# A change to a kernel

A Trainium2 kernel in raw Bass. Each change is traced through the code before it is run; then its result is given, and at the end why.

## The inputs

From the reference program:

~~~python
D_MODEL = 1024
BATCH = 1
SEQ = 1024
DEPTH = 1
DEC_BATCH = 8
DEC_SEQ = 4
PAST_LEN = 8192
PAGE_SIZE = 128
MIX_WIDTH = D_MODEL
POOL_WIDTH = MIX_WIDTH // 2
CONV_WIDTH = MIX_WIDTH - POOL_WIDTH
POOL_WINDOWS = (2, 4, 8, 16)
N_POOL_GROUPS = len(POOL_WINDOWS)
POOL_GROUP = POOL_WIDTH // N_POOL_GROUPS
POOL_STATE = max(POOL_WINDOWS) - 1
CONV_KERNEL = 31
CONV_STATE = CONV_KERNEL - 1
N_IN = POOL_WIDTH + 2 * CONV_WIDTH
PEER_HEADS = 8
PEER_KEY_DIM = 256
PEER_HALF = PEER_KEY_DIM // 2
N_KEYS = 128
N_EXPERTS = N_KEYS * N_KEYS
PEER_TOPK = 16
PEER_BLOCK = 128
N_MOD = 6
EPS = 1e-6
kernel_name = 'hybrid_pool_conformer_peer_adaln_step'
_drawn_inputs = setup_inputs
def setup_inputs(seed: int = 0) -> dict:
    key = jax.random.key(seed)
    ks = jax.random.split(key, 24)
    f32 = jnp.float32
    nrm = lambda k, shp, s: (jax.random.normal(k, shp, f32) * s).astype(f32)
    D = D_MODEL
    return {
        'x_prompt': nrm(ks[0], (BATCH, SEQ, D), 1.0),
        'x_sample': nrm(ks[1], (DEC_BATCH, DEC_SEQ, D), 1.0),
        'state_pool': nrm(ks[2], (DEPTH, DEC_BATCH, POOL_STATE, POOL_WIDTH), 1.0),
        'state_conv': nrm(ks[3], (DEPTH, DEC_BATCH, CONV_STATE, CONV_WIDTH), 0.5),
        'c_prompt': nrm(ks[4], (BATCH, D), 1.0),
        'c_sample': nrm(ks[5], (DEC_BATCH, D), 1.0),
        'w_ada': nrm(ks[6], (DEPTH, D, N_MOD * D), 0.5 * D ** -0.5),
        'b_ada': nrm(ks[7], (DEPTH, N_MOD * D), 0.02),
        'g_norm1': 1.0 + nrm(ks[8], (DEPTH, D), 0.05),
        'g_norm2': 1.0 + nrm(ks[9], (DEPTH, D), 0.05),
        'w_in': nrm(ks[10], (DEPTH, D, N_IN), D ** -0.5),
        'b_in': nrm(ks[11], (DEPTH, N_IN), 0.02),
        'w_pool': nrm(ks[12], (DEPTH, N_POOL_GROUPS, POOL_GROUP, POOL_GROUP), POOL_GROUP ** -0.5),
        'pool_scale': 1.0 + nrm(ks[13], (DEPTH, POOL_WIDTH), 0.1),
        'conv_w': nrm(ks[14], (DEPTH, CONV_KERNEL, 1, CONV_WIDTH), CONV_KERNEL ** -0.5),
        'conv_b': nrm(ks[15], (DEPTH, CONV_WIDTH), 0.02),
        'ln_g': 1.0 + nrm(ks[16], (DEPTH, CONV_WIDTH), 0.05),
        'ln_b': nrm(ks[17], (DEPTH, CONV_WIDTH), 0.02),
        'w_out': nrm(ks[18], (DEPTH, MIX_WIDTH, D), MIX_WIDTH ** -0.5),
        'b_out': nrm(ks[19], (DEPTH, D), 0.02),
        'w_query': nrm(ks[20], (DEPTH, D, PEER_HEADS * PEER_KEY_DIM), D ** -0.5),
        'sub_keys': nrm(ks[21], (DEPTH, PEER_HEADS, 2, N_KEYS, PEER_HALF), PEER_HALF ** -0.5),
        'u_table': nrm(ks[22], (DEPTH, N_EXPERTS, D), D ** -0.5),
        'v_table': nrm(ks[23], (DEPTH, N_EXPERTS, D), PEER_HEADS ** -0.5),
        'g_final': 1.0 + nrm(jax.random.fold_in(key, 99), (D,), 0.05),
    }
def setup_inputs(seed=0):
    import zlib
    import numpy as np
    out = dict(_drawn_inputs(seed))
    spreads = {}
    factors = {'g_norm2': 4.178,
     'b_in': 2.816,
     'pool_scale': 2.735,
     'conv_b': 8.0,
     'ln_g': 6.482,
     'ln_b': 21.447,
     'b_out': 6.887}
    for name, (base, spread) in spreads.items():
        noise = np.random.default_rng([zlib.crc32(name.encode()), seed]).standard_normal(out[name].shape)
        drawn = base * np.exp(spread * noise) if base else spread * noise
        out[name] = __import__('jax').numpy.asarray(drawn.astype(out[name].dtype))
    for name, factor in factors.items():
        out[name] = (out[name] * factor).astype(out[name].dtype)
    return out
~~~

## The kernel

This version passes the check below. Parts that the changes do not touch are left out, as marked.

~~~python
from contextlib import ExitStack
import concourse.bass as bass
from concourse import mybir
F32 = mybir.dt.float32
U32 = mybir.dt.uint32
ALU = mybir.AluOpType
ACT = mybir.ActivationFunctionType
AX = mybir.AxisListType.X
P = 128
D = 1024
KC = D // P
T = 1024
NB = T // P
NS = 8
TS = 4
S = NS * TS
NT = T + S
NR = 1 + NS
G = 4
WIN = [2, 4, 8, 16]
PS = 15
CK = 31
CS = CK - 1
GW = G * P
EPS = 1e-6
H = 8
K = 16
NKEY = 128
HALF = 512
CH = 4
NCH = P // CH
NSG = S // 4
PARTS = 4
PK = H * K // PARTS
PIECES = 6
NU = 6
NV = 6
RING = 5
LAST = NB - 1
SB = NB
GROUPS = [[0], [1], [2, 3], [4, 5], [6, 7, SB]]
NG = len(GROUPS)
GROUP_OF = {b: g for g, bs in enumerate(GROUPS) for b in bs}
SPAN = [None, (0, NCH - 1), (NCH - 1, 2 * NCH - 1), (2 * NCH - 1, 4 * NCH - 2), (4 * NCH - 1, 6 * NCH - 2)]
MAXP = 2 * P
MAXN = MAXP + S
W_IN, W_OUT, W_Q = (2, 1, 0), (0, 1), (0, 1, 2, 3)
TILES = [("ada", n) for n in range(4)] + [("in", 0, m) for m in range(3)] + [("ada", n) for n in range(4, 10)]
TILES += [("out", 0, h) for h in range(2)] + [("q", 0, q) for q in range(PARTS)] + [("ada", 10), ("ada", 11)]
FIRST = len(TILES)
for g_ in range(1, NG):
    TILES += [("in", g_, m) for m in range(3)] + [("out", g_, h) for h in range(2)] + [("q", g_, q) for q in range(PARTS)]
TILE_NO = {t: i for i, t in enumerate(TILES)}
PLACE = [i % 3 if i < FIRST else (i - FIRST) % 2 for i in range(len(TILES))]
NTH = [sum(1 for j in range(i) if PLACE[j] == PLACE[i]) for i in range(len(TILES))]
BEFORE = [max([j for j in range(i) if PLACE[j] == PLACE[i]], default=None) for i in range(len(TILES))]
def rows(b):
    return P if b < NB else S
TOPS = [(part, b) for bs in GROUPS for part in range(PARTS) for b in bs if b != SB] + [(part, SB) for part in range(PARTS)]
TOP_NO = {x: i for i, x in enumerate(TOPS)}
def query_no(part, b):
    return TOP_NO[part, b]
def query_steps(todo, samples=False):
    def query(part, b):
        out = [("q", part, b, i) for i in range(2)] if b != SB else []
        if samples and b == LAST:
            out.append(("qs", part))
        return out
    out = query(*todo[0]) + [("s", *todo[0]), ("gap", 1)]
    for i, x in enumerate(todo):
        more, was = todo[i + 1:i + 2], todo[i - 1:i]
        out += [st for m in more for st in query(*m)] + [("top", *x, 0)] + [("s", *m) for m in more]
        out += [("exp", *w) for w in was] + [("top", *x, 1), ("top", *x, 2)] + [("nrm", *w) for w in was]
        out += [("turn", w[1]) for w in was if w[0] == PARTS - 1] + [("top", *x, 3), ("top", *x, 4), ("top", *x, 5)]
    return out + [("gap", 1), ("exp", *todo[-1]), ("gap", 1), ("nrm", *todo[-1]), ("turn", todo[-1][1])]
def mixer_steps(g):
    bs = GROUPS[g]
    out = [("state",), ("gap", 1)] if SB in bs else []
    for b in bs:
        out += [("xn", b), ("gap", 2), ("x", b)]
    out += [("gap", 2)] if SB in bs else []
    out += [("in", g, m, c) for m in range(3) for c in range(G)]
    out += [("conv", g, c, i) for c in range(G) for i in range(4)]
    out += [("pool", g, c, 0) for c in range(G)] + [("pool", g, G - 1, 1)]
    out += [("mean", g), ("gap", 2), ("var", g), ("gap", 1), ("silu", g), ("gap", 1)]
    a = bs[0]
    mix = {b: [("out", b, i) for i in range(4)] for b in bs}
    out += mix[a] + [("gap", 2), ("norm", a)]
    for b in bs[1:]:
        if b != SB:
            out += mix[b] + [("turn2", a)] + (mix[SB] if SB in bs else []) + [("gap", 2), ("norm", b), ("gap", 3), ("turn2", b)]
        else:
            out += [("gap", 3), ("norm", b)]
    if len(bs) == 1 or SB in bs:
        out += [("gap", 3), ("turn2", bs[-1])]
    return out
COST = {"state": 4, "xn": 3, "x": 2, "mean": 2, "var": 2, "silu": 2, "out": 4.5, "norm": 4, "turn2": 2, "q": 0.3, "qs": 2, "s": 0.8,
        "top": 2.4, "nrm": 0.5, "turn": 0.3, "state_out": 2}
COST_BLOCK = {"in": 1.7, "conv": 1.9, "pool": 1.4}
def lay_out():
    slots = [[] for _ in range((NB + 1) * NCH)]
    def cost(i):
        if i[0] in COST_BLOCK:
            return COST_BLOCK[i[0]] * sum(rows(b) for b in GROUPS[i[1]]) / P
        return COST.get(i[0], 0)
    def spread(items, s0, s1):
        left, gaps, at, last = sum(cost(i) for i in items), sum(i[1] for i in items if i[0] == "gap"), float(s0), s0
        for i in items:
            if i[0] == "gap":
                gaps -= i[1]
                at = max(at, last + i[1])
                continue
            if i[0] == "norm" and int(at) % NCH >= NCH - 9:
                at = float(int(at) + NCH - int(at) % NCH)
            last = int(at)
            slots[last].append(i)
# ... lines 117 to 120 left out
    for part in range(1, PARTS):
        first += [("top", part, 0, 0), ("exp", part - 1, 0), ("top", part, 0, 1), ("top", part, 0, 2), ("nrm", part - 1, 0)]
        first += [("top", part, 0, i) for i in range(3, PIECES)]
    spread(first + [("gap", 1), ("exp", PARTS - 1, 0), ("gap", 1), ("nrm", PARTS - 1, 0), ("turn", 0)], 0, 18)
    for g in range(1, NG):
        steps = mixer_steps(g) + [("gap", 1)] + query_steps([(part, b) for part in range(PARTS) for b in GROUPS[g] if b != SB], SB in GROUPS[g])
        spread(steps, *SPAN[g])
    end = SPAN[-1][1]
    spread(query_steps([(part, SB) for part in range(PARTS)]) + [("gap", 1)] + [("state_out", s) for s in range(4)], end, min(end + 2 * NCH - 8, NB * NCH - 4))
    return slots
def build(nc, x_prompt, x_sample, state_pool, state_conv, c_prompt, c_sample, w_ada, b_ada, g_norm1, g_norm2,
          w_in, b_in, w_pool, pool_scale, conv_w, conv_b, ln_g, ln_b, w_out, b_out, w_query, sub_keys,
          u_table, v_table, g_final, y_prompt, y_sample, pool_prompt, conv_prompt, pool_sample, conv_sample):
    x1_dram = nc.dram_tensor("x1_scratch", [NT, D], F32, kind="Internal").ap()
    h2_dram = nc.dram_tensor("h2_scratch", [NB + 1, P, D], F32, kind="Internal").ap()
    mod_dram = nc.dram_tensor("mod_scratch", [12, P, P], F32, kind="Internal").ap()
    with ExitStack() as ctx:
        def sb(name, shape, dt=F32):
            return ctx.enter_context(nc.sbuf_tensor(name, shape, dt))
        def sem(name):
            return ctx.enter_context(nc.semaphore(name))
        ps = [ctx.enter_context(nc.psum_tensor(f"bank{i}", [P, HALF], F32)) for i in range(8)]
        acc = ps[0:2]
        PAIR = ((2, 3), (4, 5))
        PROJ = (4, 5, 2, 3)
# ... lines 146 to 154 left out
        cw = sb("cw", [P, CK, G])
        modt = sb("modt", [P, 2, KC, NR])
        keyt = sb("keyt", [P, 2 * H, NKEY])
        wpn = sb("wpn", [P, G, P])
# ... lines 159 to 162 left out
        gfin = sb("gfin", [P, D])
        wring = sb("wring", [P, 2, KC, HALF])
        hbuf = sb("hbuf", [P, 2464])
        h1t = hbuf[:, 0:KC * MAXN].rearrange("p (k n) -> p k n", k=KC)
        sq, rs = h1t[:, 0:G], h1t[:, G]
        bout = hbuf[0:1, (G + 1) * MAXN:(G + 1) * MAXN + D]
        mixt = sb("mixt", [P, 2 * G, MAXN])
        mflat = mixt[:, :, :].rearrange("p k n -> p (k n)")
        h2t = [hbuf[:, i * D:(i + 1) * D].rearrange("p (k t) -> p k t", k=KC) for i in range(2)]
        h2t.append(mflat[:, 0:KC * S].rearrange("p (k t) -> p k t", k=KC))
        qts = mflat[:, D:D + 4 * PARTS * S].rearrange("p (q a t) -> p q a t", q=PARTS, a=4)
        st_out = hbuf[0:S, 0:4 * GW].rearrange("p (s n) -> p s n", s=4)
# ... lines 175 to 210 left out
        XB, XW = 24, 280
# ... lines 212 to 215 left out
        third = v_ring[:, 0:4, :].rearrange("p a (b n) -> p (a b) n", n=HALF)
        ct = y[:, 0:KC * S].rearrange("p (k r) -> p k r", k=KC)
        modst = y[:, KC * S:KC * S + 2 * P].rearrange("p (n c) -> p n c", n=2)
        places = [wring[:, 0], wring[:, 1], third]
        krow = v_ring[:, 4:6, :].rearrange("p a (b k) -> p (a b) k", k=P)
# ... lines 221 to 224 left out
        def diag_at(g, c, j):
            d = c * CK + j
            if g == 0:
                d %= 56
                return diag0[:, d] if d < 48 else dring[:, d - 48]
            return dring[:, d % 8]
        NQ = 8
        DIAGS0 = 56
        def batch_no(g, c, q):
            return (g * G + c) * NQ + q
        def batch_freed(g, c, q):
            if g == 0:
                first = c * CK + q * 4
                last = min(first + 4, (c + 1) * CK) - 1
                if last < DIAGS0:
                    return 0
                return (last - DIAGS0) // CK * NQ + (last - DIAGS0) % CK // 4 + 1
            first = c * CK + q * 4
            last = min(first + 4, (c + 1) * CK) - 1
            if last < 8:
                return g * G * NQ
            return batch_no(g, (last - 8) // CK, (last - 8) % CK // 4) + 1
# ... lines 247 to 273 left out
            sem(n) for n in ("q_ps", "qt_ready", "qs_ps", "qs_ready", "s_ps", "s_taken", "s_used", "top_ready", "exp_ready", "found"))
        eidt_ps, eidt_ready, fold_ready = sem("eidt_ps"), sem("eidt_ready"), sem("fold_ready")
        u_free, v_free, gel_ready, act_ready, act_ps, act_taken, x_ready, acc_free, fin_ss, fin_std, y_ready = (
            sem(n) for n in ("u_free", "v_free", "gel_ready", "act_ready", "act_ps", "act_taken", "x_ready", "acc_free", "fin_ss", "fin_std", "y_ready"))
        steps = lay_out()
        DVE_LAG = 1
        SPREAD_AT = (0, 1, 10, 18)
        norm_phase = {0: -1}
        for s_, todo in enumerate(steps):
            for step in todo:
                if step[0] == "norm":
                    norm_phase[step[1]] = (s_ + DVE_LAG) // NCH
        normed = [sum(1 for b in norm_phase if norm_phase[b] <= p) for p in range(NB + 1)]
        turned = [sum(1 for s_ in range((p + 1) * NCH) for step in steps[s_] if step[0] == "turn") for p in range(NB + 1)]
        def s_at(part, b):
            return s_sb[:, query_no(part, b) % 2] if b else s0[:, part]
        def norm_tile(b):
            return h2[:, (norm_phase[b] + 1) % 2]
        def cols(b):
            i = GROUPS[GROUP_OF[b]].index(b)
            return i * P, rows(b)
        def pair(b):
            return PAIR[GROUPS[GROUP_OF[b]].index(b) % 2]
        def prompt_cols(g):
            return P * sum(1 for b in GROUPS[g] if b < NB)
        def all_cols(g):
            return sum(rows(b) for b in GROUPS[g])
        def tile_used(i):
            t = TILES[i]
            if t[0] == "ada":
                return mod_ps, t[1] + 1
            if t[0] == "in":
                return proj_ps, 3 * G * t[1] + G * (t[2] + 1)
            b = GROUPS[t[1]][-1]
            if t[0] == "out":
                return mix_ps, b + 1
            return (qs_ps, t[2] + 1) if b == SB else (q_ps, query_no(t[2], b) + 1)
        XUSE = []
        for bs in GROUPS:
            XUSE += ([("state", 0), ("state", 1)] if SB in bs else []) + [("x", b) for b in bs] + [("x1", b) for b in bs]
            XUSE += [("fold", SB)] if SB in bs else []
        XNO = {use: i for i, use in enumerate(XUSE)}
        XDMAS = [1 if use[0] != "fold" else 4 for use in XUSE]
        transfers = [[] for _ in range((NB + 1) * NCH)]
        for s_, todo in enumerate(steps):
            for step in todo:
# ... lines 320 to 328 left out
                elif kind == "out" and step[2] == 3:
                    b, g = step[1], GROUP_OF[step[1]]
                    transfers[s_ + 1].append(("x1", b))
                    if b == LAST:
                        transfers[s_ + 1].append(("gt1",))
                    if b == SB:
                        transfers[s_ + 1].append(("xr", XNO["fold", SB]))
                    if b == GROUPS[g][-1]:
                        done = [("out", g, h) for h in range(2)]
                elif kind == "norm":
# ... lines 339 to 342 left out
                    if b < NB and XUSE[XNO["x1", b] + 2][0] != "fold":
                        transfers[s_ + 2].append(("xr", XNO["x1", b] + 2))
                elif kind == "q" and step[3] == 1 and step[2] == GROUPS[GROUP_OF[step[2]]][-1]:
                    done = [("q", GROUP_OF[step[2]], step[1])]
                elif kind == "qs":
                    done = [("q", GROUP_OF[SB], step[1])]
                elif kind == "state_out":
                    transfers[s_ + 1].append(("state", step[1]))
                transfers[s_] += [("tile", TILE_NO[t] + 2) for t in done if TILE_NO[t] + 2 < len(TILES)]
        def xr_at(*use):
            return xr[:, XNO[use] % 2]
        def xr_wait(eng, *use):
            i = XNO[use]
            eng.wait_ge(xr_in[i % 2], 16 * sum(XDMAS[i % 2:i + 1:2]))
        block = ctx.enter_context(nc.Block())
        @block.sync
        def _(sp):
            def tile(i):
                if BEFORE[i] is not None:
                    sp.wait_ge(*tile_used(BEFORE[i]))
                kind = TILES[i][0]
                if kind == "ada":
                    src = w_ada[0, :, TILES[i][1] * HALF:(TILES[i][1] + 1) * HALF]
                elif kind == "in":
                    m = W_IN[TILES[i][2]]
                    src = w_in[0, :, m * GW:(m + 1) * GW]
                elif kind == "out":
                    src = w_out[0, :, TILES[i][2] * HALF:(TILES[i][2] + 1) * HALF]
                else:
                    src = w_query[0, :, TILES[i][2] * HALF:(TILES[i][2] + 1) * HALF]
                sp.dma_start(places[PLACE[i]], src.rearrange("(k p) n -> p k n", p=P)).then_inc(w_at[PLACE[i]], 16)
            def mod_store(n):
                sp.wait_ge(mod_taken, n + 1)
                sp.dma_start(mod_dram[n], modst[:, n % 2]).then_inc(mod_stored[n % 2], 16)
            def mod_row(out, n, r, count, ready):
                src = mod_dram[2 * n:2 * n + 2].rearrange("n (j q) c -> q n j c", q=S)[r]
                sp.dma_start(out.rearrange("p (n j c) -> p n j c", n=2, j=4), src.unsqueeze(0).broadcast_to([count, 2, 4, P])).then_inc(ready, 16)
            def mod_wait(n):
                for i in range(2):
                    sp.wait_ge(mod_stored[i], 16 * (n - 1))
# ... lines 383 to 406 left out
            def bout_load(g):
                sp.wait_ge(proj_ps, 3 * G * (g + 1))
                sp.dma_start(bout, b_out).then_inc(bout_in, 16)
            def x1_store(b):
                sp.wait_ge(x1_ready, b + 1)
                if b >= 2:
                    sp.wait_ge(x1_stored[b % 2], 16 * (b // 2))
                sp.dma_start(x1_dram[b * P:b * P + rows(b), :], xr_at("x1", b)[0:rows(b)]).then_inc(x1_stored[b % 2], 16)
            def h2_store(b):
                sp.wait_ge(h2_ready, b + 1)
                if b >= 2:
                    sp.wait_ge(h2_stored[b % 2], 16 * (b // 2))
                sp.dma_start(h2_dram[b], norm_tile(b)).then_inc(h2_stored[b % 2], 16)
            def h2_load(p):
                n = normed[p - 1]
                sp.wait_ge(h2_ps, n)
                for i in range(2):
                    sp.wait_ge(h2_stored[i], 16 * ((n + 1 - i) // 2))
                if p >= 2:
                    sp.wait_ge(u_free, P * (p - 1))
                sp.dma_start(h2[:, p % 2], h2_dram[p]).then_inc(h2_in, 16)
            def y_load(b):
                sp.wait_ge(x1_stored[b % 2], 16 * (b // 2 + 1))
                sp.dma_start(y[:, :], x1_dram[b * P:(b + 1) * P, :]).then_inc(y_in, 16)
            def y_store(b):
                sp.wait_ge(y_ready, b + 1)
                sp.dma_start(y_prompt[0, b * P:(b + 1) * P, :], y[:, :]).then_inc(y_stored, 16)
                sp.wait_ge(y_stored, (b + 1) * 16)
            def sample_gt1():
                sp.wait_ge(x1_ready, NB)
                for r in range(NS):
                    mod_row(gt1[r * TS:(r + 1) * TS, :], 2, 1 + r, TS, gt1_in)
            def sample_mod2():
                sp.wait_ge(h2_ready, NB)
                for q in range(4):
                    for r in range(NS):
                        p0 = q * S + r * TS
                        for a, n in ((S2, 3), (A2, 4)):
                            mod_row(mod2[p0:p0 + TS, a], n, 1 + r, TS, mod2_in)
            def state_store(s):
                sp.wait_ge(st_ready, s + 1)
                if s == 0:
                    sp.dma_start(pool_prompt[0, 0], st_out[0:PS, 0]).then_inc(st_stored, 16)
                elif s == 1:
                    sp.dma_start(conv_prompt[0, 0], st_out[0:CS, 1]).then_inc(st_stored, 16)
                else:
                    for b in range(NS):
                        if s == 2:
                            sp.dma_start(pool_sample[0, b, PS - TS:PS, :], st_out[b * TS:(b + 1) * TS, 2]).then_inc(st_stored, 16)
                        else:
                            sp.dma_start(conv_sample[0, b, CS - TS:CS, :], st_out[b * TS:(b + 1) * TS, 3]).then_inc(st_stored, 16)
# ... lines 458 to 538 left out
        def _(pool):
# ... lines 540 to 564 left out
            def u_fetch(b, k):
                n = b * P + k
                if k % PK == 0:
                    if b < NB:
                        pool.wait_ge(found, query_no(k // PK, b) + 1)
                    else:
                        pool.wait_ge(fold_ready, 1)
                if n >= NU:
                    pool.wait_ge(u_free, n - NU + 1)
                col = eid[:, b % RING, k:k + 1] if b < NB else eids[:, k:k + 1]
                pool.indirect_dma_start(u_ring[:, n % NU], None, u_table[0], bass.IndirectOffsetOnAxis(ap=col, axis=0)
                                        ).then_inc(u_in[n % NU], 16)
            def v_fetch(b, i):
                n = b * P + i
                if i == 0:
                    pool.wait_ge(eidt_ready, b + 1)
                if n == 0:
                    pool.wait_ge(mod_ps, 12)
                if n >= NV:
                    pool.wait_ge(v_free, n - NV + 1)
                t = S * (i % 4) + i // 4 if b < NB else i
                pool.indirect_dma_start(v_ring[:, n % NV], None, v_table[0],
                                        bass.IndirectOffsetOnAxis(ap=eidt[:, b % RING, t:t + 1], axis=0)
                                        ).then_inc(v_in[n % NV], 16)
            for p in range(NB + 1):
                for c in range(NCH):
                    for j in range(CH):
                        if p < NB or c < NSG:
                            u_fetch(p, c * CH + j)
                    for j in range(CH):
                        if p:
                            v_fetch(p - 1, c * CH + j)
                    if p == 0 and c == NCH // 2:
                        pool.wait_ge(mod_taken, 12)
                        pool.memset(act_x[:, :, :, :], 0.0)
# ... lines 600 to 603 left out
        def _(act):
            act.wait_ge(c_in, 32)
            act.activation(csil, csil, ACT.Silu).then_inc(csil_ready, 1)
            def diagonals(g, c, q):
                n = batch_freed(g, c, q)
                if n:
                    act.wait_ge(diag_used, n)
                for j in range(4 * q, min(4 * q + 4, CK)):
                    last = act.activation(diag_at(g, c, j), ident[:, :], ACT.Copy, scale=cw[:, j, c:c + 1])
                last.then_inc(diag_ready, 1)
            def x_root(b):
                act.wait_ge(xss, b + 1)
                n = rows(b)
                act.activation(sst[0:n, b % 2, 1:2], sst[0:n, b % 2, 0:1], ACT.Sqrt, bias=eps_c[0:n, :], scale=1.0 / D).then_inc(xstd, 1)
            def x_columns(b):
                act.wait_ge(xt_ps, b + 1)
                t0, n = cols(b)
                for k in range(KC):
                    if b < NB:
                        last = act.activation(h1t[:, k, t0:t0 + n], ps[pair(b)[k // 4]][:, k % 4 * P:(k % 4 + 1) * P], ACT.Identity,
                                              bias=modt[:, 0, k, 0:1], scale=modt[:, 1, k, 0:1])
                if b == SB:
                    last = act.activation(h1t[:, :, t0:t0 + S], ps[pair(b)[0]][:, 0:KC * S].rearrange("p (k t) -> p k t", k=KC), ACT.Copy)
                last.then_inc(xt_taken, 1)
            def projected(g, m, c):
# ... lines 629 to 642 left out
            def convolved(g, c):
                act.wait_ge(diag_used, batch_no(g, c, NQ - 1) + 1)
                np = prompt_cols(g)
                last = act.activation(mixt[:, G + c, 0:np], ps[2 + c % 2][:, 0:np], ACT.Identity, bias=cb[:, c:c + 1])
                if all_cols(g) > np:
                    last = act.activation(mixt[:, G + c, np:np + S], ps[7][:, c * S:(c + 1) * S], ACT.Identity, bias=cb[:, c:c + 1])
                last.then_inc(conv_taken, 1)
            def pooled(g, c):
                act.wait_ge(pool_ps, g * G + c + 1)
                np = prompt_cols(g)
                lo = 16 if g == 0 else 0
                last = act.activation(mixt[:, c, lo:np], ps[4 + c % 2][:, lo:np], ACT.Copy, scale=psc[:, c:c + 1])
                if all_cols(g) > np:
                    last = act.activation(mixt[:, c, np:np + S], ps[7][:, P + c * S:P + (c + 1) * S], ACT.Copy, scale=psc[:, c:c + 1])
                last.then_inc(pool_taken, 1)
            def squares(g):
                act.wait_ge(xc_ready, g + 1)
                act.activation(sq[:, :, 0:all_cols(g)], mixt[:, G:2 * G, 0:all_cols(g)], ACT.Square).then_inc(sq_ready, 1)
            def ln_root(g):
                act.wait_ge(var_ps, g + 1)
                act.activation(rs[:, 0:all_cols(g)], ps[5][:, 0:all_cols(g)], ACT.Sqrt, bias=eps_c[:, :]).then_inc(lnstd_ready, 1)
            def swish(g):
                act.wait_ge(yn_ready, g + 1)
                for c in range(G):
                    m = mixt[:, G + c, 0:all_cols(g)]
                    last = act.activation(m, m, ACT.Silu, bias=lb[:, c:c + 1], scale=lg[:, c:c + 1])
                last.then_inc(cm_ready, 1)
            def h2_root(b):
                act.wait_ge(ss_done, b + 1)
                act.activation(st[:, 1:2], st[:, 0:1], ACT.Sqrt, bias=eps_c[:, :], scale=1.0 / D).then_inc(std_done, 1)
            def h2_columns(b):
                act.wait_ge(h2_ps, b + 1)
                i = GROUPS[GROUP_OF[b]].index(b)
                for h in range(2 if b < NB else 0):
                    last = act.activation(h2t[i][:, 4 * h:4 * h + 4, :], ps[pair(b)[h]][:, :].rearrange("p (a t) -> p a t", a=4), ACT.Copy)
                if b == SB:
                    last = act.activation(h2t[i], ps[pair(b)[0]][:, 0:KC * S].rearrange("p (k t) -> p k t", k=KC), ACT.Copy)
                last.then_inc(h2t_ready, 1)
            def query(part, b):
                i = query_no(part, b)
                act.wait_ge(q_ps, i + 1)
                if i:
                    act.wait_ge(s_ps, i)
                act.activation(qt[:, :, :], ps[4 + i % 2][:, :].rearrange("p (a t) -> p a t", a=4), ACT.Copy).then_inc(qt_ready, 1)
            def sample_query(part):
                act.wait_ge(qs_ps, part + 1)
                act.activation(qts[:, part], ps[2][:, 0:4 * S].rearrange("p (a t) -> p a t", a=4), ACT.Copy).then_inc(qs_ready, 1)
            def take_scores(part, b):
                i = query_no(part, b)
                act.wait_ge(s_ps, i + 1)
                if i >= PARTS + 2:
                    act.wait_ge(s_used, i - 1)
                act.activation(s_at(part, b), ps[7][:, :].rearrange("p (a m) -> p a m", a=4), ACT.Copy).then_inc(s_taken, 1)
            def softmax(part, b):
                act.wait_ge(top_ready, query_no(part, b) + 1)
                g = gate[:, b % RING, 2 * part:2 * part + 2, :]
                act.activation(g, g, ACT.Exp).then_inc(exp_ready, 1)
            def state_rows(s):
                act.wait_ge(st_ps, s + 1)
                n = (PS, CS, S, S)[s]
                act.activation(st_out[0:n, s], ps[2 + s % 2][0:n, :], ACT.Copy).then_inc(st_ready, 1)
            def gelu(b, part):
                act.wait_ge(u_free, b * P + (part + 1) * PK)
                g = dot[:, b % 2, part * PK:(part + 1) * PK]
                act.activation(g, g, ACT.Gelu).then_inc(gel_ready, 1)
            def take_weights(b):
                act.wait_ge(act_ps, b + 1)
                if b:
                    act.wait_ge(x_ready, 4 * b)
                act.activation(actt[:, :], ps[6][:, P:2 * P], ACT.Copy).then_inc(act_taken, 1)
            def spread(b, i):
                act.wait_ge(act_taken, b + 1)
# ... lines 715 to 723 left out
                spots = act_x[:, i % 2, :, XB:XB + 8 * S].rearrange("p j (r c) -> p j r c", c=S)[:, :, :, 0]
                act.activation(spots, src, ACT.Copy).then_inc(x_ready, 1)
            def fin_root(b):
                act.wait_ge(fin_ss, b + 1)
                act.activation(st[:, 3:4], st[:, 2:3], ACT.Sqrt, bias=eps_c[:, :], scale=1.0 / D).then_inc(fin_std, 1)
            act.wait_ge(key_ps, 1)
            for i in range(4):
                last = act.activation(keyt[:, 4 * i:4 * i + 4, :], ps[2 + i][:, :].rearrange("p (a m) -> p a m", a=4), ACT.Copy)
            last.then_inc(key_ready, 1)
            x_root(0)
            act.wait_ge(wp_in, 16)
            for c, w in enumerate(WIN):
                act.activation(wpw[:, c, :], wpn[:, c, :], ACT.Copy, scale=1.0 / w)
            act.drain()
            act.activation(wpn[:, :, :], wpn[:, :, :], ACT.Copy, scale=-1.0).then_inc(wp_ready, 1)
            act.wait_ge(par_ready, 1)
            ahead = [(c, q) for c in range(G) for q in range(NQ)]
# ... lines 741 to 766 left out
            for p in range(NB + 1):
                for c in range(NCH):
                    if p and c == 0:
                        take_weights(p - 1)
                    if p and c in SPREAD_AT:
                        spread(p - 1, SPREAD_AT.index(c))
                    if c == 0 and p > 1:
                        fin_root(p - 2)
                    if p < NB and c % 8 == 7:
                        gelu(p, c // 8)
                    if p == NB and c == NSG - 1:
                        gelu(NB, 0)
                    for step in steps[p * NCH + c]:
                        kind = step[0]
                        if kind == "xn":
# ... lines 782 to 819 left out
        def _(dve):
# ... lines 821 to 833 left out
            def norm_x(b):
                n = rows(b)
                x, s = xr_at("x", b)[0:n], sst[0:n, b % 2]
                xr_wait(dve, "x", b)
                dve.tensor_tensor_reduce(scratch[0:n, :], x, x, 1.0, 0.0, ALU.mult, ALU.add, s[:, 0:1]).then_inc(xss, 1)
                dve.wait_ge(xstd, b + 1)
                dve.reciprocal(s[:, 2:3], s[:, 1:2])
                dve.drain()
                dve.tensor_scalar(x, x, s[:, 2:3], None, ALU.mult).then_inc(xn_ready, 1)
            def halo(g):
                n = prompt_cols(g - 1)
                dve.wait_ge(diag_used, batch_no(g, 0, 0))
                dve.wait_ge(pool_ps, g * G)
                dve.tensor_copy(zc[:, :, 0:CS], zc[:, :, n:n + CS])
                dve.tensor_copy(zp[:, :, 0:PS], zp[:, :, n:n + PS])
                dve.drain().then_inc(head_ready, 1)
            def sample_columns():
                t0, n = cols(SB)
                dve.wait_ge(xt_taken, SB + 1)
                shape = [P, KC, NS, TS]
                hs = h1t[:, :, t0:t0 + n].rearrange("p k (b t) -> p k b t", b=NS)
                dve.tensor_tensor(hs, hs, modt[:, 1, :, 1:NR].unsqueeze(3).broadcast_to(shape), ALU.mult)
                dve.drain()
                dve.tensor_tensor(hs, hs, modt[:, 0, :, 1:NR].unsqueeze(3).broadcast_to(shape), ALU.add).then_inc(xs_ready, 1)
            def states():
                dve.wait_ge(zs_ps, 1)
                for c in range(G):
                    n = NS * PS
                    dve.tensor_copy(zps[:, c, :, 0:PS], ps[2][:, c * n:(c + 1) * n].rearrange("p (b s) -> p b s", s=PS))
                    for h in range(2):
                        last = dve.tensor_copy(zcs[:, c, h * 4:h * 4 + 4, 0:CS], ps[3 + h][:, c * n:(c + 1) * n].rearrange("p (b s) -> p b s", s=CS))
                last.then_inc(zs_ready, 1)
            def glu(g, c):
                np, bank = prompt_cols(g), ps[PROJ[c]]
                dve.wait_ge(proj_ps, 3 * G * g + G + c + 1)
                dve.wait_ge(sig_ready, g * G + c + 1)
                last = dve.scalar_tensor_tensor(out=zc[:, c, CS:CS + np], in0=bank[:, 0:np], scalar=bi[:, 4 + c:5 + c],
                                                in1=mixt[:, G + c, 0:np], op0=ALU.add, op1=ALU.mult)
                if SB in GROUPS[g]:
                    last = dve.scalar_tensor_tensor(out=zcs[:, c, :, CS:CS + TS], in0=bank[:, np:np + S].rearrange("p (b t) -> p b t", b=NS),
                                                    scalar=bi[:, 4 + c:5 + c],
                                                    in1=mixt[:, G + c, np:np + S].rearrange("p (b t) -> p b t", b=NS),
                                                    op0=ALU.add, op1=ALU.mult)
                last.then_inc(glu_done, 1)
            def edge():
                dve.wait_ge(pool_ps, G)
                a = ps[7][:, 256:320].rearrange("p (g t) -> p g t", g=G)
                z = ps[7][:, 320:384].rearrange("p (g t) -> p g t", g=G)
                m = mixt[:, 0:G, 0:16]
                dve.tensor_tensor(m, a, inv[:, :, :], ALU.mult)
                dve.drain()
                dve.tensor_tensor(m, m, z, ALU.add)
                dve.drain()
                dve.tensor_tensor(m, m, psc.unsqueeze(2).broadcast_to([P, G, 16]), ALU.mult).then_inc(edge_ready, 1)
            def centre(g):
                n = all_cols(g)
                dve.wait_ge(mean_ps, g + 1)
                m = mixt[:, G:2 * G, 0:n]
                dve.tensor_tensor(m, m, ps[4][:, 0:n].unsqueeze(1).broadcast_to([P, G, n]), ALU.subtract).then_inc(xc_ready, 1)
            def scale(g):
                n = all_cols(g)
                dve.wait_ge(lnstd_ready, g + 1)
                dve.reciprocal(rs[:, 0:n], rs[:, 0:n])
                dve.drain()
                m = mixt[:, G:2 * G, 0:n]
                dve.tensor_tensor(m, m, rs[:, 0:n].unsqueeze(1).broadcast_to([P, G, n]), ALU.mult).then_inc(yn_ready, 1)
# ... lines 900 to 929 left out
            def top16(vals, idx, src, rep):
                dve.max(vals[:, 0:8], src)
                dve.drain()
                dve.match_replace(rep, vals[:, 0:8], src, -3.0e38)
                dve.max_index(idx[:, 0:8], vals[:, 0:8], src)
                dve.drain()
                dve.max(vals[:, 8:16], rep)
                dve.drain()
                dve.max_index(idx[:, 8:16], vals[:, 8:16], rep)
                dve.drain()
            def key_top(part, b, i):
                top16(sv[:, i], si[:, i], s_at(part, b)[:, i], s_rep)
            def pair_top(j):
                dve.tensor_tensor(comb.rearrange("p (a b) -> p a b", a=K), sv[:, 2 * j].unsqueeze(2).broadcast_to([P, K, K]),
                                  sv[:, 2 * j + 1].unsqueeze(1).broadcast_to([P, K, K]), ALU.add)
                dve.drain()
                top16(fv[:, j], fpos[:, j], comb, comb_rep)
            def key_numbers(a):
                shape = [P, 2, K, K]
                dve.tensor_tensor(hot[:, :, :, :], fhalff[:, :, a * K:(a + 1) * K].unsqueeze(3).broadcast_to(shape),
                                  iota[:, :].unsqueeze(1).unsqueeze(1).broadcast_to(shape), ALU.is_equal)
                dve.drain()
                dve.tensor_tensor(hot[:, :, :, :], hot[:, :, :, :], sif[:, a:4:2, :].unsqueeze(2).broadcast_to(shape), ALU.mult)
                dve.drain()
                dve.tensor_reduce(keyno[:, a], hot[:, :, :, :], AX, ALU.add)
                dve.drain()
# ... lines 956 to 987 left out
            def normalise(part, b):
                g = gate[:, b % RING, 2 * part:2 * part + 2, :]
                dve.wait_ge(exp_ready, query_no(part, b) + 1)
                dve.tensor_reduce(fsum[:, 0:2], g, AX, ALU.add)
                dve.drain()
                dve.reciprocal(fsum[:, 0:2], fsum[:, 0:2])
                dve.drain()
                dve.tensor_tensor(g, g, fsum[:, 0:2].unsqueeze(2).broadcast_to([P, 2, K]), ALU.mult)
                dve.drain()
            def transposed_numbers(b):
                dve.wait_ge(eidt_ps, b + 1)
                n = rows(b)
                dve.tensor_copy(eidt[:, b % RING, 0:n], ps[6][:, 0:n]).then_inc(eidt_ready, 1)
            def new_states():
                dve.wait_ge(qs_ps, PARTS)
                for a, (z, n) in enumerate(((zps, PS), (zcs, CS))):
                    for c in range(G):
                        last = dve.tensor_copy(new_rows[:, a, c].rearrange("p (b t) -> p b t", b=NS), z[:, c, :, n:n + TS])
                last.then_inc(new_ready, 1)
            def chunk(b, c):
                if c == 0:
                    if b:
                        dve.wait_ge(h2_in, 16 * b)
                for j in range(CH):
                    k = c * CH + j
                    n = b * P + k
                    dve.wait_ge(u_in[n % NU], 16 * (n // NU + 1))
                    dve.tensor_tensor_reduce(u_ring[:, n % NU], u_ring[:, n % NU], h2[:, b % 2], 1.0, 0.0, ALU.mult, ALU.add,
                                             dot[:, b % 2, k:k + 1]).then_inc(u_free, 1)
                dve.drain()
# ... lines 1018 to 1046 left out
            dve.wait_ge(ct_ps, 1)
            dve.tensor_copy(ct[:, :, 0:NR], ps[7][:, 0:KC * NR].rearrange("p (k r) -> p k r", k=KC)).then_inc(ct_ready, 1)
            dve.wait_ge(bada_in, 16 * 8)
            modulation(0)
# ... lines 1051 to 1124 left out
        def _(pe):
            def tile(*t):
                i = TILE_NO[t]
                pe.wait_ge(w_at[PLACE[i]], 16 * (NTH[i] + 1))
                return places[PLACE[i]]
            def modulation(n):
                w = tile("ada", n)
                if n >= 2:
                    pe.wait_ge(mod_taken, n - 1)
                bank = ps[n % 2]
                for k in range(KC):
                    for j in range(4):
                        last = pe.matmul(bank[j * S:(j + 1) * S, 0:P], ct[:, k, :], w[:, k, j * P:(j + 1) * P],
                                         start=(k == 0), stop=(k == KC - 1))
                last.then_inc(mod_ps, 1)
            def modulation_turned(n):
                pe.wait_ge(mod_taken, n + 1)
                pe.transpose(ps[6][:, n * P:(n + 1) * P], modst[:, n % 2], ident[:, :]).then_inc(modt_ps, 1)
            def x_turned(b):
                pe.wait_ge(xn_ready, b + 1)
                n = rows(b)
                if SB in GROUPS[GROUP_OF[b]]:
                    pe.wait_ge(zs_ready, 1)
                if GROUPS[GROUP_OF[b]].index(b) == 2:
                    pe.wait_ge(xt_taken, b - 1)
                for k in range(KC):
                    out = ps[pair(b)[k // 4]][:, k % 4 * P:(k % 4 + 1) * P] if b < NB else ps[pair(b)[0]][:, k * S:(k + 1) * S]
                    last = pe.transpose(out, xr_at("x", b)[0:n, k * P:(k + 1) * P], ident[0:n, 0:n])
                last.then_inc(xt_ps, 1)
            def project(g, m, c):
                w = tile("in", g, m)
                n = all_cols(g)
                if m == 0 and c == 0:
                    pe.wait_ge(xt_taken, GROUPS[g][-1] + 1)
                    if SB in GROUPS[g]:
                        pe.wait_ge(xs_ready, 1)
                if m == 1:
                    pe.wait_ge(sig_ready, g * G + c + 1)
                elif m == 2:
                    pe.wait_ge(glu_done, g * G + c + 1)
                for k in range(KC):
                    last = pe.matmul(ps[PROJ[c]][:, 0:n], w[:, k, c * P:(c + 1) * P], h1t[:, k, 0:n], start=(k == 0), stop=(k == KC - 1))
                last.then_inc(proj_ps, 1)
            def convolve(g, c, q0, q1):
                np = prompt_cols(g)
                if q0 == 0:
                    pe.wait_ge(glu_done, g * G + c + 1)
                    if c == 0:
                        pe.wait_ge(hp_ready, g * G + G)
                    if SB in GROUPS[g]:
                        pe.wait_ge(conv_taken, g * G + c)
                    elif c >= 2:
                        pe.wait_ge(conv_taken, g * G + c - 1)
                for q in range(q0, q1):
                    pe.wait_ge(diag_ready, batch_no(g, c, q) + 1)
                    for j in range(4 * q, min(4 * q + 4, CK)):
                        last = pe.matmul(ps[2 + c % 2][:, 0:np], diag_at(g, c, j), zc[:, c, j:j + np], start=(j == 0), stop=(j == CK - 1))
                        if SB in GROUPS[g]:
                            last = pe.matmul(ps[7][:, c * S:(c + 1) * S], diag_at(g, c, j), zcs[:, c, :, j:j + TS],
                                             start=(j == 0), stop=(j == CK - 1))
                    last.then_inc(diag_used, 1)
            def pool_out(g, c, n0, n1):
# ... lines 1187 to 1189 left out
                if n0:
                    pass
                elif SB in GROUPS[g]:
                    pe.wait_ge(conv_taken, g * G + G)
                    pe.wait_ge(pool_taken, g * G + c)
# ... lines 1195 to 1197 left out
                for n, (m, i) in list(enumerate(taps))[n0:n1]:
                    last = pe.matmul(ps[4 + c % 2][:, 0:np], m, zp[:, c, PS - i:PS - i + np], start=(n == 0), stop=(n == w))
                if SB in GROUPS[g]:
                    for n, (m, i) in list(enumerate(taps))[n0:n1]:
                        last = pe.matmul(ps[7][:, P + c * S:P + (c + 1) * S], m, zps[:, c, :, PS - i:PS - i + TS], start=(n == 0), stop=(n == w))
# ... lines 1203 to 1208 left out
            def mean(g):
                n = all_cols(g)
                pe.wait_ge(conv_taken, g * G + G)
                pe.wait_ge(pool_taken, g * G + G)
                for c in range(G):
                    last = pe.matmul(ps[4][:, 0:n], mean_w[:, :], mixt[:, G + c, 0:n], start=(c == 0), stop=(c == G - 1))
                last.then_inc(mean_ps, 1)
            def variance(g):
                n = all_cols(g)
                pe.wait_ge(sq_ready, g + 1)
                for c in range(G):
                    last = pe.matmul(ps[5][:, 0:n], mean_w[:, :], sq[:, c, 0:n], start=(c == 0), stop=(c == G - 1))
                last.then_inc(var_ps, 1)
            def mix(b, h, k0):
                g = GROUP_OF[b]
                i = GROUPS[g].index(b)
                w = tile("out", g, h)
                t0, n = cols(b)
# ... lines 1227 to 1232 left out
                if first and i == 2:
                    pe.wait_ge(h2t_ready, b - 1)
                bank = ps[pair(b)[h]][0:n, :]
                if k0 == 0:
                    pe.matmul(bank, ones1[0:1, 0:n], bout[:, h * HALF:(h + 1) * HALF], start=True, stop=False)
                for k in range(k0, k0 + KC // 2):
                    last = pe.matmul(bank, mixt[:, k, t0:t0 + n], w[:, k, :], start=False, stop=(k == KC - 1))
                if h and k0:
                    last.then_inc(mix_ps, 1)
            def h2_turned(b):
                pe.wait_ge(h2_ready, b + 1)
                for k in range(KC):
                    if b < NB:
                        last = pe.transpose(ps[pair(b)[k // 4]][:, k % 4 * P:(k % 4 + 1) * P], norm_tile(b)[:, k * P:(k + 1) * P], ident[:, :])
                    else:
                        last = pe.transpose(ps[pair(b)[0]][:, k * S:(k + 1) * S], norm_tile(b)[0:S, k * P:(k + 1) * P], ident[0:S, 0:S])
                last.then_inc(h2_ps, 1)
            def query(part, b, a0):
                g = GROUP_OF[b]
                w, i = tile("q", g, part), query_no(part, b)
                if part == 0 and b == GROUPS[g][0] and a0 == 0:
                    pe.wait_ge(h2t_ready, GROUPS[g][-1] + 1)
                h = h2t[GROUPS[g].index(b)]
                for a in range(a0, a0 + 2):
                    for k in range(KC):
                        last = pe.matmul(ps[4 + i % 2][:, a * P:(a + 1) * P], w[:, k, a * P:(a + 1) * P], h[:, k, :],
                                         start=(k == 0), stop=(k == KC - 1))
                if a0:
                    last.then_inc(q_ps, 1)
            def sample_query(part):
                w = tile("q", GROUP_OF[SB], part)
                if part:
                    pe.wait_ge(qs_ready, part)
                for a in range(4):
                    for k in range(KC):
                        last = pe.matmul(ps[2][:, a * S:(a + 1) * S], w[:, k, a * P:(a + 1) * P], h2t[2][:, k, :],
                                         start=(k == 0), stop=(k == KC - 1))
                last.then_inc(qs_ps, 1)
            def scores(part, b):
                i = query_no(part, b)
                if b < NB:
                    pe.wait_ge(qt_ready, i + 1)
                else:
                    pe.wait_ge(qs_ready, part + 1)
                if i:
                    pe.wait_ge(s_taken, i)
                for a in range(4):
                    if b < NB:
                        last = pe.matmul(ps[7][:, a * P:(a + 1) * P], qt[:, a, :], keyt[:, part * 4 + a, :], start=True, stop=True)
                    else:
                        for j in range(4):
                            last = pe.matmul(ps[7][j * S:(j + 1) * S, a * P:(a + 1) * P], qts[:, part, a, :], keyt[:, part * 4 + a, :],
                                             start=True, stop=True)
                last.then_inc(s_ps, 1)
            def numbers(b, p):
                pe.wait_ge(found, query_no(PARTS - 1, b) + 1)
                if b:
                    pe.wait_ge(eidt_ready, b)
                if p:
                    pe.wait_ge(act_taken, p)
                n = rows(b)
                pe.transpose(ps[6][:, 0:n], eidf[0:n, b % 3, :], ident[0:n, 0:n]).then_inc(eidt_ps, 1)
            def states_turned():
                xr_wait(pe, "state", 0)
                xr_wait(pe, "state", 1)
                for c in range(G):
                    n = NS * PS
                    pe.transpose(ps[2][:, c * n:(c + 1) * n], sprow[:, c * P:(c + 1) * P], ident[0:n, 0:n])
                    for h in range(2):
                        last = pe.transpose(ps[3 + h][:, c * n:(c + 1) * n], scrow[:, h, c * P:(c + 1) * P], ident[0:n, 0:n])
                last.then_inc(zs_ps, 1)
            def states_out(s):
                g = NG - 1
                if s == 0:
                    pe.wait_ge(new_ready, 1)
                if s >= 2:
                    pe.wait_ge(st_ready, s - 1)
                t = prompt_cols(g)
                for c in range(G):
                    src = (zp[:, c, t:t + PS], zc[:, c, t:t + CS], new_rows[:, 0, c], new_rows[:, 1, c])[s]
                    n = (PS, CS, S, S)[s]
                    last = pe.transpose(ps[2 + s % 2][0:n, c * P:(c + 1) * P], src, ident[:, :])
                last.then_inc(st_ps, 1)
            def weights(b):
                pe.wait_ge(act_ready, b + 1)
                pe.wait_ge(eidt_ready, turned[min(b, LAST)])
                if b:
                    pe.wait_ge(act_taken, b)
                if b < NB:
                    pe.transpose(ps[6][:, P:2 * P], act_w[:, :], ident[:, :]).then_inc(act_ps, 1)
                else:
                    pe.matmul(ps[6][:, P:P + S], act_w[:, :], sel[:, :], start=True, stop=True).then_inc(act_ps, 1)
            def tokens(b, c):
# ... lines 1326 to 1328 left out
                if c == 0 and b:
                    pe.wait_ge(acc_free, b)
                n_rows = NCH if b < NB else NSG
                a = XB + 31 * r - 8 * i
                for j0 in (0, 2):
# ... lines 1334 to 1344 left out
            pe.wait_ge(csil_ready, 1)
            for k in range(KC):
                last = pe.transpose(ps[7][:, k * NR:(k + 1) * NR], csil[:, k * P:(k + 1) * P], ident[0:NR, 0:NR])
            last.then_inc(ct_ps, 1)
# ... lines 1349 to 1377 left out
            for h in range(2):
                for k0 in (0, 4):
                    mix(0, h, k0)
            h2_turned(0)
            for part in range(PARTS):
# ... lines 1383 to 1426 left out
_INS = ['x_prompt', 'x_sample', 'state_pool', 'state_conv', 'c_prompt', 'c_sample', 'w_ada', 'b_ada', 'g_norm1', 'g_norm2',
        'w_in', 'b_in', 'w_pool', 'pool_scale', 'conv_w', 'conv_b', 'ln_g', 'ln_b', 'w_out', 'b_out', 'w_query', 'sub_keys',
        'u_table', 'v_table', 'g_final']
_OUTS = [(1, T, D), (NS, TS, D), (1, 1, PS, GW), (1, 1, CS, GW), (1, NS, PS, GW), (1, NS, CS, GW)]
def kernel(**inputs):
# ... lines 1432 to 1437 left out
    for name in _INS:
        a = _np.ascontiguousarray(inputs[name])
        arrays[f"in_{name}_dram"] = a
        args.append(nc.dram_tensor(f"in_{name}_dram", a.shape, _mybir.dt.from_np(a.dtype), kind="ExternalInput").ap())
    for i, shape in enumerate(_OUTS):
        args.append(nc.dram_tensor(f"out_{i}_dram", shape, _mybir.dt.float32, kind="ExternalOutput").ap())
# ... lines 1444 to 1447 left out
~~~

## The check

Each version is built for the chip and then run in the instruction-level simulator with its race detector on. The run must end, and the outputs must be finite and agree with the reference within bounds. A version can fail by a data race, a semaphore race, a deadlock, NaN or inf, wrong values, a read of memory that it has not written, or a refusal by the build. The simulator fills memory that was never written with NaN and refuses most reads of bytes that still belong to an earlier tile.

## Change 1, to the kernel above

~~~diff
--- before.py
+++ after.py
@@ -38,10 +38,10 @@
 RING = 5
 LAST = NB - 1
 SB = NB
-GROUPS = [[0], [1], [2, 3], [4, 5], [6, 7, SB]]
+GROUPS = [[0], [1, 2], [3, 4], [5, 6], [7, SB]]
 NG = len(GROUPS)
 GROUP_OF = {b: g for g, bs in enumerate(GROUPS) for b in bs}
-SPAN = [None, (0, NCH - 1), (NCH - 1, 2 * NCH - 1), (2 * NCH - 1, 4 * NCH - 2), (4 * NCH - 1, 6 * NCH - 2)]
+SPAN = [None, (0, NCH - 1), (NCH - 1, 3 * NCH - 2), (3 * NCH - 1, 5 * NCH - 2), (5 * NCH - 1, 7 * NCH - 2)]
 MAXP = 2 * P
 MAXN = MAXP + S
 W_IN, W_OUT, W_Q = (2, 1, 0), (0, 1), (0, 1, 2, 3)
@@ -90,6 +90,8 @@
         if b != SB:
             out += mix[b] + [("turn2", a)] + (mix[SB] if SB in bs else []) + [("gap", 2), ("norm", b), ("gap", 3), ("turn2", b)]
         else:
+            if b == bs[1]:
+                out += mix[SB] + [("gap", 2), ("turn2", a)]
             out += [("gap", 3), ("norm", b)]
     if len(bs) == 1 or SB in bs:
         out += [("gap", 3), ("turn2", bs[-1])]
@@ -292,6 +294,8 @@
         def cols(b):
             i = GROUPS[GROUP_OF[b]].index(b)
             return i * P, rows(b)
+        def h2_cols(b):
+            return h2t[2] if b == SB else h2t[GROUPS[GROUP_OF[b]].index(b)]
         def pair(b):
             return PAIR[GROUPS[GROUP_OF[b]].index(b) % 2]
         def prompt_cols(g):
@@ -672,11 +676,10 @@
                 act.activation(st[:, 1:2], st[:, 0:1], ACT.Sqrt, bias=eps_c[:, :], scale=1.0 / D).then_inc(std_done, 1)
             def h2_columns(b):
                 act.wait_ge(h2_ps, b + 1)
-                i = GROUPS[GROUP_OF[b]].index(b)
                 for h in range(2 if b < NB else 0):
-                    last = act.activation(h2t[i][:, 4 * h:4 * h + 4, :], ps[pair(b)[h]][:, :].rearrange("p (a t) -> p a t", a=4), ACT.Copy)
+                    last = act.activation(h2_cols(b)[:, 4 * h:4 * h + 4, :], ps[pair(b)[h]][:, :].rearrange("p (a t) -> p a t", a=4), ACT.Copy)
                 if b == SB:
-                    last = act.activation(h2t[i], ps[pair(b)[0]][:, 0:KC * S].rearrange("p (k t) -> p k t", k=KC), ACT.Copy)
+                    last = act.activation(h2_cols(b), ps[pair(b)[0]][:, 0:KC * S].rearrange("p (k t) -> p k t", k=KC), ACT.Copy)
                 last.then_inc(h2t_ready, 1)
             def query(part, b):
                 i = query_no(part, b)
@@ -1252,7 +1255,7 @@
                 w, i = tile("q", g, part), query_no(part, b)
                 if part == 0 and b == GROUPS[g][0] and a0 == 0:
                     pe.wait_ge(h2t_ready, GROUPS[g][-1] + 1)
-                h = h2t[GROUPS[g].index(b)]
+                h = h2_cols(b)
                 for a in range(a0, a0 + 2):
                     for k in range(KC):
                         last = pe.matmul(ps[4 + i % 2][:, a * P:(a + 1) * P], w[:, k, a * P:(a + 1) * P], h[:, k, :],
@@ -1265,7 +1268,7 @@
                     pe.wait_ge(qs_ready, part)
                 for a in range(4):
                     for k in range(KC):
-                        last = pe.matmul(ps[2][:, a * S:(a + 1) * S], w[:, k, a * P:(a + 1) * P], h2t[2][:, k, :],
+                        last = pe.matmul(ps[2][:, a * S:(a + 1) * S], w[:, k, a * P:(a + 1) * P], h2_cols(SB)[:, k, :],
                                          start=(k == 0), stop=(k == KC - 1))
                 last.then_inc(qs_ps, 1)
             def scores(part, b):
~~~

### Trace

1. The diff, hunk by hunk.
- `GROUPS` becomes [[0],[1,2],[3,4],[5,6],[7,SB]]. This moves `GROUP_OF`, `TOPS`, `XUSE` (xr slots), `cols`, `pair`, `prompt_cols` and `all_cols`.
- `SPAN` becomes (0,31), (31,94), (95,158), (159,222); `end` goes from 190 to 222.
- `mixer_steps`: when SB is `bs[1]`, `mix[SB]`, a gap and `("turn2", a)` come before `("norm", SB)`.
- New `h2_cols(b)`: `h2t[2]` for SB, otherwise `h2t[index]`.
- ACT `h2_columns`, PE `query` and `sample_query` use `h2_cols`.

2. `h2_cols`. For prompt blocks the index is 0 or 1, the same hbuf views. SB has index 1 now but still maps to `h2t[2]` (mflat 0:256), which ACT writes and `sample_query` reads. `query` for block 7 waits `h2t_ready >= 9`, which counts all nine `h2_columns` calls. `h2t[2]` overlays `mixt[:, 0, 0:256]`; its write follows `h2_ps >= 9`, raised by a transpose that PE issues after `mix[SB]`, and the Trainium skill's "TensorE: Matmul & The Clock Gate" states that matmuls finish in program order. The overlay is safe.

3. Step order of the last group: mix[7], norm 7, mix[SB], turn2 7, norm SB, turn2 SB. `mix_ps`, `h2_ready` and `h2_ps` count 8 then 9, in block order. Widths: `prompt_cols(4)` = 128, `all_cols(4)` = 160 ≤ `MAXN` = 288; `cols(SB)` = (128, 32); `states_out` takes `t = prompt_cols(g)` = 128; `halo(4)` takes n = 256. All in bounds.

4. Banks for SB. `pair(7)` = (2,3), `pair(SB)` = (4,5); before, SB had (2,3). The index-2 waits (`xt_taken >= b - 1`, `h2t_ready >= b - 1`) no longer fire. Are they needed? `x_turned(SB)` writes bank 4 after `zs_ready >= 1`, which covers the DVE read of `ps[3 + h]`. mix[SB] writes banks 4,5 while DVE reads block 7 from banks 2,3: different banks. `h2_turned(SB)` writes bank 4 after `h2_ready >= 9`. These close.

5. Does the prompt-wide `h2t[0]` write clobber `bout` before mix[SB] reads it? `bout` = hbuf columns 5·288 = 1440 to 2463; `h2t[0]` = columns 0 to 1023, `h2t[1]` = 1024 to 2047. Only `h2t[1]` overlaps. In the last group nothing writes `h2t[1]`; in two-block groups turn2 b follows mix[b]. No clobber.

6. `XUSE` and xr slots. New numbering: x0=0, x1·0=1; x1=2, x2=3, x1·1=4, x1·2=5; 6 to 9 for blocks 3,4; 10 to 13 for 5,6; state0=14, state1=15, x7=16, xSB=17, x1·7=18, x1·SB=19, fold=20. The printed transfers:
- `("out", SB, 3)` loads `XNO["fold", SB]` = 20, slot 0, whose earlier user is x1·7.
- `("norm", 7)`: `XUSE[18 + 2]` is fold, so skipped.
- `("norm", 6)`: `XUSE[13 + 2]` is state1, loaded.
In the old layout the fold (22) shared its slot with x1·7 (20) as well, but norm 7 came after `("out", SB, 3)`; now norm 7 comes first, which is no later a release. What frees the slot sits in `xr_load`, left out, as are lines 320–328 and 339–342.

7. Group 1 now holds two blocks in slots 0 to 31, one phase. Norm 1 and norm 2 both fall in phase 0 at best: `norm_phase` = 0, so `norm_tile` = `h2[:, 1]` for both. `chunk(0)` reads `h2[:, 0]` in phase 0, so no clash there. Block 2's norm overwrites `h2[:, 1]` after turn2 1 and after `h2_store(1)`; the wait is in `norm`, left out. `h2_load(1)` then waits `h2_ps >= normed[0]` = 3 and both stores, and reloads block 1. That closes if both norms have phase 0.

8. Could a norm leave phase 0? `spread` has `if i[0] == "norm" and int(at) % NCH >= NCH - 9: at = ...` the next phase start, so a norm at slot 23 or later jumps to 32. Cost of group 1: xn, x 10; in 12·3.4 = 40.8; conv 16·3.8 = 60.8; pool 5·2.8 = 14; mean, var, silu 6; out 8·4.5 = 36; norm 8; turn2 4; queries 8·(0.6+0.8+14.4+0.5) + 0.6 = 131. Total about 311. Gaps: mixer 2+2+2+1+1+2+2+3 = 15, then 1, then 3 in `query_steps`: 19 of the 31 slots. A gap sets `at` to at least `last + gap`. The work shares about 12 slots. Norm 1 comes after 150 cost units (about 6 slots) and 10 gap slots, at most slot 16; norm 2 after 174 units and 12 gap slots, at most about slot 19. The advance line is left out; under a plain share of 31 slots norm 2 lands near slot 17 to 22. Both estimates are below 23, with a thin margin in the second.

9. Deadlines. `u_fetch(b, 0)` in phase b waits `found >= query_no(0, b) + 1`; `TOPS` is part-major per group, so block 1 needs all of group 1 by its parts. Group 1 ends at 31, before phase 1. Group 2 (blocks 3,4) ends at 94 < 96; group 3 (5,6) at 158 < 160; group 4 (7) at 222 < 224. The sample queries span 222 to min(278, 252) = 252, before phase 8 at 256. DVE runs one slot late (`DVE_LAG`), still inside. No group's steps run into the phase that needs them.

10. Rings. `eid`, `gate`, `eidt` use `b % 5`. Group 2 writes blocks 3,4 in phases 1–2, while blocks 0 to 2 are live: slots 3,4 against 0,1,2. Group 3 writes block 5 (slot 0) and 6 (slot 1) from slot 95, in practice phase 4, when blocks 3,4 are live and `v_fetch(1)` ended in phase 2. Block 7 (slot 2) is written in phases 5–6. SB (slot 3) in phase 7. `eidf[b % 3]`: 1,2; 0,1; 2,0; 1; SB 2. No live slot is reused.

11. Banks 6 and 7. `weights(b)` waits `eidt_ready >= turned[min(b, LAST)]`, computed from the new steps; turns 1 and 2 fall in phase 0, giving `turned[0]` = 3. `weights(0)` is consumed at `take_weights(0)` in phase 1, after both turns. `numbers` waits `act_taken >= p`; the sample turn now lies in phase 7, where `take_weights(6)` runs at c = 0. Bank 6 stays ordered. `take_scores` waits `s_used >= i - 1` for i ≥ 6; i = 4, 5 are now (0,1), (0,2), slots 0 and 1, first uses.

12. `sample_query` writes bank 2 after `query`'s `h2t_ready >= 9`, covering ACT's read of block 7's transposes in banks 2,3. `sample_mod2` waits `h2_ready >= 8` and `sample_gt1` waits `x1_ready >= 8`; both come from block 7's steps, which precede mix[SB] and norm SB. `tile_used` for "out" gives `mix_ps >= 9`, for "q" `qs_ps`. No cycle shows.

13. Weighing. The printed lines show no certain fault; counts, deadlines and rings adapt to the new groups. The riskiest access is ACT's write of `h2_cols(SB)` over `mixt`, closed by `act.wait_ge(h2_ps, b + 1)`, next to the reload of `h2[:, 1]`, closed by the waits in `h2_load`. Residual risks, in order: a race or deadlock in the compressed phase 0 (step 8) or in xr loading tuned to the old groups (step 6), both in lines left out. The forecast is a pass, with moderate confidence.

Verdict before the run: it passes the check (chance of passing: 56 in 100).

### Result

The version passed the check. It also gave the right result on a Trainium2 chip.

## Why change 1 passed

A near version deadlocked:

~~~text
DeadlockException: Deadlock detected!
simulate(): machine quiescent with 11 timeline(s) still parked — deadlock:
  Core 0: DVE is stuck at I-15504 (CustomDveAnt, kernel.py:919): xr_in0 (Sem109) is 160 and must be >= 224. Everything found on this core that adds to it has run; SP I-329 (DMACopy, kernel.py:408) is the last in program order.
  Core 0: SP is stuck at I-436 (EventSemaphore, just before kernel.py:421): h2_ready (Sem185) is 8 and must be >= 9. DVE I-15513 (TensorTensor, kernel.py:929) would add 1, but comes 8 instructions after I-15504, where DVE is stuck.
[cut]
~~~

From that version to this one:

~~~diff
--- before.py
+++ after.py
@@ -91,4 +91,6 @@
             out += mix[b] + [("turn2", a)] + (mix[SB] if SB in bs else []) + [("gap", 2), ("norm", b), ("gap", 3), ("turn2", b)]
         else:
+            if b == bs[1]:
+                out += mix[SB] + [("gap", 2), ("turn2", a)]
             out += [("gap", 3), ("norm", b)]
     if len(bs) == 1 or SB in bs:
~~~

The weakest place was the loop in `mixer_steps`. The only line there that emitted the sample block's mixing was `(mix[SB] if SB in bs else [])`, inside the branch `if b != SB:`. In the passing kernel the last group was [6, 7, SB], so block 7 took that branch and carried `mix[SB]` along. With [7, SB], `bs[1:]` is [SB] alone and the branch never runs. The added `if b == bs[1]: out += mix[SB] + [("gap", 2), ("turn2", a)]` restores the steps.

The rule comes from the code: transfers are queued from steps, and `xr_wait` counts every use of its slot in `XUSE` up to the one awaited. In the printed lines the fold load is queued only at `kind == "out" and step[2] == 3` with `b == SB`. Its index is 20, so it goes to slot 0. The slot-0 uses are 0, 2, …, 18 with one DMA each and 20 with four: 10·16 = 160 without the fold, 14·16 = 224 with it. The message gives exactly these: `xr_in0` is 160 and must reach 224. DVE is therefore likely in the sample block's norm, waiting for the fold; that line is left out. Its `h2_ready` increment comes later, so SP stops at 8 of 9, likely in `h2_store(SB)`.

The trace in hindsight. Step 3 decided it: its order includes `mix[SB]` and turn2 7. Step 6 placed the fold load correctly but never noted that it exists only through the new hunk.

Step 6 is false at "the fold (22) shared its slot with x1·7 (20)": `XUSE` has 21 entries in both layouts, and the old numbering also gives the fold 20 and x1·7 18. That the two share slot 0 holds.

Step 7's ordering of the `h2[:, 1]` overwrite, step 6's slot release and step 8's slot estimates rested on left-out lines; step 12's "No cycle shows" was not traced through them. The pass settles that these neither race nor deadlock in the simulator; the slots where the norms land are not shown.

To carry over. When the grouping that feeds a step generator changes, run the generator by hand for each new group shape and check that every block still gets every step, above all steps emitted from another block's branch. Then match each cumulative semaphore target against the transfers those steps queue.
